# A change to a kernel

A Trainium2 kernel in Tile. Each change is traced through the code before it is run; then its result is given, and at the end why.

## The inputs

From the reference program:

~~~python
D_MODEL = 1024
BATCH = 1
SEQ = 256
DEPTH = 1
HEAD_DIM = 64
Q_BLOCK = 128
A_HEADS = 4
IDX_HEADS = 4
IDX_DIM = 32
DSA_TOPK = 256
B_HEADS = 4
N_NSA_KV = 6
CMP_BLOCK = 32
CMP_STRIDE = 16
CMP_HIDDEN = 256
SLC_BLOCK = 64
SLC_TOPN = 16
WINDOW = 512
FORCE_SCORE = 1e9
C_HEADS = 4
C_VDIM = 2 * HEAD_DIM
N_BUCKETS = 32
MAX_DISTANCE = 128
N_BIAS_HEADS = A_HEADS + B_HEADS + C_HEADS
N_EXPERTS = 32
TOP_K = 4
D_FF = D_MODEL
SWIGLU_LIMIT = 7.0
SWIGLU_ALPHA = 1.702
DN_ALPHA = (2 * DEPTH) ** 0.25
DN_BETA = (8 * DEPTH) ** -0.25
LN_EPS = 1e-5
A_W = A_HEADS * HEAD_DIM
B_W = B_HEADS * HEAD_DIM
C_W = C_HEADS * C_VDIM
IN_SIZES = (A_HEADS * HEAD_DIM, HEAD_DIM, HEAD_DIM,
            IDX_HEADS * IDX_DIM, IDX_DIM, IDX_HEADS,
            B_HEADS * HEAD_DIM, N_NSA_KV * HEAD_DIM, 3 * B_HEADS,
            C_HEADS * 2 * HEAD_DIM, C_HEADS * 2 * HEAD_DIM, C_W,
            3 * D_MODEL)
D_IN = sum(IN_SIZES)
kernel_name = "hybrid_dsa_nsa_diff_moe_deepnorm_adaln"
def setup_inputs(seed: int = 0) -> dict:
    key = jax.random.key(seed)
    ks = jax.random.split(key, 32)
    L, D = DEPTH, D_MODEL
    cmp_in = CMP_BLOCK * HEAD_DIM
    return {
        "x": _normal(ks[0], (BATCH, SEQ, D), 1.0),
        "c": _normal(ks[1], (BATCH, D), 1.0),
        "rel_bias": _normal(ks[2], (N_BUCKETS, N_BIAS_HEADS), 0.5),
        "mod_attn_w": _normal(ks[3], (L, D, 3 * D), 0.1 * D ** -0.5),
        "mod_attn_b": _normal(ks[4], (L, 3 * D), 0.02),
        "w_in": _normal(ks[5], (L, D, D_IN), D ** -0.5),
        "cmp_pos": _normal(ks[6], (L, 2, CMP_BLOCK, HEAD_DIM), 0.1),
        "cmp_w1": _normal(ks[7], (L, 2, cmp_in, CMP_HIDDEN), cmp_in ** -0.5),
        "cmp_w2": _normal(ks[8], (L, 2, CMP_HIDDEN, HEAD_DIM), CMP_HIDDEN ** -0.5),
        "diff_lambda": _normal(ks[9], (L, 4, HEAD_DIM), 0.1),
        "diff_norm_g": 1.0 + _normal(ks[10], (L, C_VDIM), 0.02),
        "w_branch_a": _normal(ks[11], (L, A_W, D), A_W ** -0.5),
        "w_branch_b": _normal(ks[12], (L, B_W, D), B_W ** -0.5),
        "w_branch_c": _normal(ks[13], (L, C_W, D), C_W ** -0.5),
        "w_out": _normal(ks[14], (L, D, D), DN_BETA * D ** -0.5),
        "ln1_g": 1.0 + _normal(ks[15], (L, D), 0.02),
        "ln1_b": _normal(ks[16], (L, D), 0.02),
        "mod_ffn_w": _normal(ks[17], (L, D, 3 * D), 0.1 * D ** -0.5),
        "mod_ffn_b": _normal(ks[18], (L, 3 * D), 0.02),
        "router_w": _normal(ks[19], (L, D, N_EXPERTS), D ** -0.5),
        "router_b": _normal(ks[20], (L, N_EXPERTS), 0.01),
        "exp_w_gu": _normal(ks[21], (L, N_EXPERTS, D, 2 * D_FF), D ** -0.5),
        "exp_b_gu": _normal(ks[22], (L, N_EXPERTS, 2 * D_FF), 0.02),
        "exp_w_down": _normal(ks[23], (L, N_EXPERTS, D_FF, D), DN_BETA * D_FF ** -0.5),
        "exp_b_down": _normal(ks[24], (L, N_EXPERTS, D), 0.02),
        "ln2_g": 1.0 + _normal(ks[25], (L, D), 0.02),
        "ln2_b": _normal(ks[26], (L, D), 0.02),
    }
def setup_inputs(seed=0):
    import zlib
    import numpy as np
    out = dict(_drawn_inputs(seed))
    spreads = {}
    factors = {'cmp_pos': 3.288,
     'diff_lambda': 5.356,
     'diff_norm_g': 6.158,
     'router_b': 4.155,
     'exp_b_gu': 8.0,
     'exp_b_down': 6.38,
     'ln2_g': 2.801,
     'ln2_b': 2.803}
    for name, (base, spread) in spreads.items():
        noise = np.random.default_rng([zlib.crc32(name.encode()), seed]).standard_normal(out[name].shape)
        drawn = base * np.exp(spread * noise) if base else spread * noise
        out[name] = __import__('jax').numpy.asarray(drawn.astype(out[name].dtype))
    for name, factor in factors.items():
        out[name] = (out[name] * factor).astype(out[name].dtype)
    return out
~~~

## The kernel

This version passes the check below. Parts that the changes do not touch are left out, as marked.

~~~python
import math
from contextlib import ExitStack
import numpy as np
import concourse.bass as bass
import concourse.tile as tile
from concourse import mybir
F32 = mybir.dt.float32
F32R = mybir.dt.float32r
I32 = mybir.dt.int32
AF = mybir.ActivationFunctionType
OP = mybir.AluOpType
AX = mybir.AxisListType
# ... lines 13 to 15 left out
LAM_INIT = 0.2
# ... lines 17 to 26 left out
def _constants():
    p = np.arange(128)[:, None]
    j = np.arange(128)[None, :]
    parts = [
# ... lines 31 to 45 left out
        ("row", p),
    ]
    at, arrays = 0, []
    for name, a in parts:
        a = np.asarray(a, np.float32)
        CONSTS[name] = (at, a.shape[1])
        at += a.shape[1]
        arrays.append(a)
# ... lines 54 to 65 left out
class Stream:
    def __init__(self, nc, pool, ahead):
        self.nc, self.pool, self.ahead = nc, pool, ahead
        self.todo, self.highs, self.lows, self.parts, self.at = [], 0, 0, {}, {}
        self.extra, self.phase = None, 0
    def raw(self, ap, n=2048):
        r = self.pool.tile([128, 2048], F32, tag="raw", name="raw", bufs=RAW_BUFS)
        self.nc.sync.dma_start(out=r[:, :n], in_=ap)
        return r
    def tile(self, tag, half=None):
        if self.extra is not None and (half - self.phase) % 7 < 3:
            return self.extra.tile([128, 1024], F32R, tag=tag + "2", name=tag, bufs=3)
        return self.pool.tile([128, 1024], F32R, tag=tag, name=tag, bufs=4)
    def add(self, key, get, n=2048):
        self.at[key] = len(self.todo)
        self.todo.append((key, get, n))
    def high(self, last):
        while self.highs <= min(last, 2 * len(self.todo) - 1):
            half = self.highs
            u, s = divmod(half, 2)
# ... lines 86 to 90 left out
            hi = self.tile("hi", half)
            self.nc.scalar.activation(hi[:, :m], src, AF.Copy)
            self.parts[half] = [src, hi, None, m]
            self.highs += 1
    def low(self, last):
        while self.lows <= min(last, self.highs - 1):
            part = self.parts[self.lows]
            src, hi, _, m = part
# ... lines 99 to 101 left out
    def ensure(self, half):
        while self.lows <= min(half, 2 * len(self.todo) - 1):
            self.high(self.lows)
            self.low(self.lows)
    def use(self, key, s):
# ... lines 107 to 109 left out
        _, hi, lo, m = self.parts.pop(h)
        return lambda a, w: (hi[:, a:a + w], lo[:, a:a + w])
def body(tc, A, taps=None):
    nc = tc.nc
    ctx = ExitStack()
    V, ACT, PE, POOL = nc.vector, nc.scalar, nc.tensor, nc.gpsimd
    with ctx:
        wp = ctx.enter_context(tc.tile_pool(name="w", bufs=1))
        cp = ctx.enter_context(tc.tile_pool(name="const", bufs=1))
        psp = ctx.enter_context(tc.tile_pool(name="ps", bufs=8, space=bass.MemoryType.PSUM))
        dp = ctx.enter_context(tc.tile_pool(name="dram", bufs=1, space=bass.MemoryType.DRAM))
        ctx.enter_context(tc.manual_schedule(engines={mybir.EngineType.PE, mybir.EngineType.SP, mybir.EngineType.Pool}))
        W = Stream(nc, wp, 3)
        def ps():
            return psp.tile([128, 512], F32, tag="b", name="b")
        def mm(out, x, w, start, stop, **kw):
            PE.matmul(out, x, w, start=start, stop=stop, skip_group_check=True, **kw)
        def mm3(out, w, xh, xl, start, stop):
            mm(out, w[0], xh, start, False)
            mm(out, w[1], xh, False, False)
            mm(out, w[0], xl, False, stop)
        def mm3b(out, xh, xl, w, start, stop):
            mm(out, xh, w[0], start, False)
            mm(out, xh, w[1], False, False)
            mm(out, xl, w[0], False, stop)
        cst = cp.tile([128, A["cst"].shape[1]], F32, name="cst")
        def C(name, rows=128):
            at, n = CONSTS[name]
            return cst[:rows, at:at + n]
        eps = cp.tile([128, 1], F32, name="eps")
        V.memset(eps, EPS)
        scol = cp.tile([128, 8], F32, name="scol")
        pp = cp.tile([128, 2, 64], F32, name="pp")
        cnt = cp.tile([128, 32], F32, name="cnt")
        def s8(shape, name, dt=F32):
            return cp.tile(shape, dt, tag="s8", name=name, bufs=6)
        g2d = dp.tile([1, D], F32, name="g2d")
        modd = dp.tile([2, D], F32, name="modd")
        p1 = ExitStack()
# ... lines 149 to 157 stand in the diff
                return q.tile(list(shape), F32, tag="s15", name=name, bufs=9)
            def sm(name, shape):
                return q.tile(list(shape), F32, name=name)
            mb = sm("mb", (128, 16))
            POOL.dma_start(out=mb, in_=A["moda_b"])
            crow = s4("crow")
            nc.sync.dma_start(out=crow, in_=A["crow"].partition_broadcast(128))
            xT = s8([128, 8, S], "xT")
            moda = {0: W.raw(A["moda"][0])}
            nc.sync.dma_start(out=xT[:, 0:2], in_=A["xT"][:, 0:2])
            wg1 = {0: W.raw(A["wg1"][0], 1504)}
            srow = s4("srow")
            ACT.activation(srow, crow, AF.Tanh, scale=0.5)
            V.scalar_tensor_tensor(srow, srow, 1.0, crow, op0=OP.add, op1=OP.mult)
            tab = sm("tab", (33, 12))
            onehot = s15("onehot", (33, 384))
            pos = sm("pos", (128, 2, 16))
            w2 = s2("w2", (128, 2, 2, 2, 64))
            dl = s1("dl", (128, 256))
            gC = sm("gC", (128, 128))
            rw = s1("rw", (128, 8, 32))
            rb = sm("rb", (32, 1))
            POOL.memset(tab, 1.0)
            def small_loads():
                nc.sync.dma_start(out=ccol, in_=A["ccol"])
                nc.sync.dma_start(out=cst, in_=A["cst"])
                nc.sync.dma_start(out=tab[0:32], in_=A["rel"])
                nc.sync.dma_start(out=onehot, in_=A["onehot"])
                nc.sync.dma_start(out=pos, in_=A["cpos"])
                for dup in range(2):
                    nc.sync.dma_start(out=w2[:, :, :, dup], in_=A["cw2"])
                nc.sync.dma_start(out=dl, in_=A["dlam"].partition_broadcast(128))
                nc.sync.dma_start(out=gC, in_=A["dnorm"].partition_broadcast(128))
                nc.sync.dma_start(out=rw, in_=A["rw"])
                nc.sync.dma_start(out=rb, in_=A["rb"])
            ccol = sm("ccol", (128, 8))
            mod = sm("mod", (128, 16))
            sc1 = sm("sc1", (128, 8))
            hh = s8([128, 8, S], "hh", F32R)
            hl = s8([128, 8, S], "hl", F32R)
            g1 = [ps() for _ in range(7)]
            g1w = {}
            def g1_prepare(k):
                r = moda.pop(k) if k in moda else W.raw(A["moda"][k])
                w = wg1.pop(k) if k in wg1 else W.raw(A["wg1"][k], 1504)
# ... lines 203 to 206 left out
                junk = s4("junk")
                for s in (1, 0):
                    V.tensor_tensor_reduce(out=junk, in0=r[:, s * D:(s + 1) * D], in1=srow, scale=0.5,
                                           scalar=mb[:, s * 8 + k:s * 8 + k + 1], op0=OP.mult, op1=OP.add,
                                           accum_out=mod[:, s * 8 + k:s * 8 + k + 1])
                V.tensor_scalar(sc1[:, k:k + 1], mod[:, 8 + k:9 + k], 1.0, None, op0=OP.add)
                ht = s1("ht", (128, S))
                ACT.activation(ht, xT[:, k], AF.Identity, scale=sc1[:, k:k + 1], bias=mod[:, k:k + 1])
                ACT.activation(hh[:, k], ht, AF.Copy)
                V.tensor_sub(hl[:, k], ht, hh[:, k].bitcast(F32))
                for half, pieces in enumerate((
                    ((0, 896, w[:, 0:896], None),),
                    ((0, 384, w[:, 896:1280], None),
                     (384, 512, w[:, None, 1280:1312].to_broadcast([128, 4, 32]), "p (c e) -> p c e"),
                     (512, 896, w[:, 1312:1504].rearrange("p (c e) -> p c e", c=3)[:, :, None, :]
                      .to_broadcast([128, 3, 2, 64]), "p (c r e) -> p c r e")),
                )):
                    hi, lo = W.tile("hi"), W.tile("lo")
                    def view(t, a, b, how):
                        if how is None:
                            return t[:, a:b]
                        return t[:, a:b].rearrange(how, e=src.shape[-1], c=src.shape[1])
                    for a, b, src, how in pieces:
                        ACT.activation(view(hi, a, b, how), src, AF.Copy)
                    for a, b, src, how in pieces:
                        V.tensor_sub(view(lo, a, b, how), src, view(hi.bitcast(F32), a, b, how))
                    g1w[k, half] = (hi, lo)
            def g1_multiply(k):
                for half in range(2):
                    hi, lo = g1w.pop((k, half))
                    for n in range(7):
                        blk = 7 * half + n
                        o = g1[blk // 2][:, (blk % 2) * 256:(blk % 2) * 256 + 256]
                        c = slice(n * 128, (n + 1) * 128)
                        mm3(o, (hi[:, c], lo[:, c]), hh[:, k], hl[:, k], k == 0 and blk % 2 == 0, k == 7)
            g1_prepare(0)
            for k in range(8):
                if k < 7:
                    g1_prepare(k + 1)
                g1_multiply(k)
            ACT.activation(scol, ccol, AF.Tanh, scale=0.5)
            V.scalar_tensor_tensor(scol, scol, 1.0, ccol, op0=OP.add, op1=OP.mult)
            V.tensor_scalar(scol, scol, 0.5, None, op0=OP.mult)
            W.add("u0", lambda: A["wu0"], 1664)
            SEQ = (("c", 0), ("cmp", 0), ("c", 1), ("cmp", 1), ("cmp", 2), ("c", 2), ("cmp", 3), ("c", 3))
            for name, u in SEQ:
                if name == "c":
                    W.add(("c", u), lambda u=u: A["wck"][u] if u < 2 else A["wcv"][u - 2])
                else:
                    W.add(("cmp", u), lambda u=u: A["cw1"][u // 2, u % 2])
            for u in range(12):
                W.add(("mg", u), lambda u=u: A["wmg"][u])
            for name, u in (("br", 0), ("br", 1), ("out", 0), ("br", 2), ("out", 1), ("br", 3), ("out", 2), ("out", 3)):
                W.add((name, u), lambda name=name, u=u: A["w" + name][u])
            W.ensure(2)
            qT = s8([128, 8, S], "qT")
            kT = s4("kT", (128, 3, S))
            ix = s2("ix", (128, 2, S))
            kvt = s1("kvt", (128, S))
            def bank(i):
                return g1[i].rearrange("p (a t) -> p a t", a=2)
            ACT.activation(ix[:, 0], g1[0][:, 0:256], AF.Copy)
            V.tensor_copy(ix[:, 1], g1[5][:, 0:256])
            ACT.activation(qT[:, 0], g1[0][:, 256:512], AF.Copy, scale=0.125)
            V.tensor_copy(kT[:, 0], g1[5][:, 256:512])
            V.tensor_scalar(qT[:, 7], g1[4][:, 0:256], 0.125, None, op0=OP.mult)
            ACT.activation(kvt, g1[4][:, 256:512], AF.Copy)
            ACT.activation(qT[:, 1:3], bank(1), AF.Copy, scale=0.125)
            V.tensor_copy(kT[:, 1:3], bank(6))
            ACT.activation(qT[:, 3:5], bank(2), AF.Copy, scale=0.125)
            ACT.activation(qT[:, 5:7], bank(3), AF.Copy, scale=0.125)
            vpad = s4("vpad", (128, 2, 448))
            POOL.memset(vpad, 0.0)
            iw = sm("iw", (128, 2, 4))
            bg = sm("bg", (128, 2, 4, 3))
            bb = [ps(), ps()]
            for s in range(2):
# ... lines 284 to 300 left out
            def bias_tile(f):
                t = s4("bias", (128, 4, 256))
# ... lines 303 to 305 left out
            for i in range(2):
# ... lines 307 to 309 left out
                ACT.activation(bg[:, i], bb[i][:, 196:208].rearrange("p (h c) -> p h c", h=4), AF.Tanh, scale=0.5)
# ... lines 311 to 313 left out
            for h in range(4):
                b = ps()
                rows = slice(32 * h, 32 * h + 32)
                mm(b[:, 0:128], ix[rows, 0, 0:128], ix[rows, 1, 0:128], True, True, tile_position=(32 * h, 0))
                mm(b[:, 128:384], ix[rows, 0, 128:256], ix[rows, 1, :], True, True, tile_position=(32 * h, 0))
                t = s15("isc")
                ACT.activation(t, b[:, 0:384], AF.Relu, scale=32 ** -0.5)
                isc.append(t)
# ... lines 322 to 330 left out
            m8 = [sm(f"m8{i}", (128, 8)) for i in range(2)]
            def take(rounds):
                for _ in range(rounds):
                    for i, wk in enumerate((work[:, 0:128], work[:, 128:384])):
                        V.max(out=m8[i], in_=wk)
                    for i, wk in enumerate((work[:, 0:128], work[:, 128:384])):
                        V.match_replace(out=wk, in_to_replace=m8[i], in_values=wk, imm_value=TAKEN)
            blks = []
            for j in range(2):
                blk, bs = s1("blk", (128, 16, 16)), s2("bs", (128, 16, 2, 16), F32R)
                V.memset(blk, 0.0)
                for odd in range(2):
                    rows = slice(64 * odd, 64 * odd + 64)
                    a = (kvt if odd == j else sw)[rows, odd:odd + 1]
                    a = bass.AP(tensor=a.tensor, offset=a.offset, ap=[list(a.ap[0]), [2, 16], [16, 15]])
                    V.tensor_tensor(blk[rows, :, 0:15], a, pos[rows, j, :, None].to_broadcast([64, 16, 15]), OP.add)
                ACT.activation(bs[:, :, 0], blk, AF.Copy)
                V.tensor_sub(bs[:, :, 1], blk, bs[:, :, 0].bitcast(F32))
                blks.append(bs)
            hb = ps()
            def compress(u):
                j, kh = divmod(u, 2)
                for s in range(2):
                    w = W.use(("cmp", u), s)
                    for k4 in range(4):
                        x = blks[j][:, 8 * kh + 4 * s + k4].rearrange("p r n -> p (r n)")
                        for n, part in enumerate(w(k4 * 256, 256)):
                            mm(hb[:32, j * 256:j * 256 + 256], x, part, u + s + k4 + n == 0,
                               (kh, s, k4, n) == (1, 1, 3, 1))
            ckT = s4("ckT", (128, 4, S))
            bk = [ps(), ps()]
            cv = s4("cv", (128, 2, 512))
# ... lines 363 to 393 left out
            hp = s2("hp", (32, 512))
            hid = sm("hid", (128, 2, 2, 16))
            chp = []
            def compressed_0():
                chp.append(ps())
# ... lines 399 to 401 left out
            gx = sm("gx", (128, 4, 15))
            gt = sm("gt", (128, 4, 15))
            hidv = s1("hidv", (128, 2, 4, 32))
            POOL.memset(hidv, 0.0)
            vc = s1("vc", (128, 2, 128))
            POOL.memset(vc, 0.0)
            Pc = s1("Pc", (128, 2, 4, 32))
            POOL.memset(Pc, 0.0)
            kc = sm("kc", (128, 16))
            cm = sm("cm", (128, 2, 4))
            cs = sm("cs", (128, 2, 4))
            PcT = s1("PcT", (128, S))
            P3 = Pc[:, :, :, 0:15].rearrange("p i h n -> p (i h) n")
            def compressed_1():
# ... lines 416 to 419 left out
                ACT.activation(gt, gt, AF.Tanh, scale=math.sqrt(2.0 / math.pi))
# ... lines 421 to 436 left out
            def compressed_4():
                for e in range(2):
                    b = ps()
                    rows = slice(64 * e, 64 * e + 64)
                    for i in range(2):
                        for pr in range(2):
                            mm(b[:, i * 32 + pr * 16:i * 32 + pr * 16 + 15], qT[rows, 2 + pr, i * 128:(i + 1) * 128],
                               kc[rows, 0:15], True, True, tile_position=(64 * e, 0))
# ... lines 445 to 450 left out
                V.tensor_tensor(P3, P3, cm.rearrange("p i h -> p (i h)")[:, :, None].to_broadcast([128, 8, 15]),
                                OP.subtract)
                ACT.activation(P3, P3, AF.Exp)
# ... lines 454 to 462 left out
                    PE.transpose(b[:, i * 128:(i + 1) * 128], Pc[:, i].rearrange("p h n -> p (h n)"), C("ident"))
                ACT.activation(PcT, b[:, 0:256], AF.Copy)
            for name, u in SEQ:
                if name == "cmp":
                    compress(u)
                else:
                    (keys if u < 2 else values)(u % 2)
            for i in range(2):
                ACT.activation(cv[:, i], bb[i], AF.Copy)
            V.tensor_scalar(work, work, TAKEN / 2, NEG, op0=OP.is_gt, op1=OP.mult)
            tg = {}
            tgx = s8([128, 4, 512], "tgx")
            gbank = {}
            def gate_half(u, s):
                w = W.use(("mg", u), s)
                if s == 0:
                    gbank[u] = ps()
                b = gbank[u]
                for blk in range(2):
                    for k4 in range(4):
                        k = 4 * s + k4
                        mm3(b[:, blk * 256:blk * 256 + 256], w(k4 * 256 + blk * 128, 128), hh[:, k], hl[:, k],
                            k == 0 and blk == 0, k == 7)
            def gate_out(u):
                t = tgx[:, u] if u < 4 else s2("tg")
                ACT.activation(t, gbank.pop(u), AF.Tanh, scale=0.5)
                tg[u // 3, u % 3] = t
            R = {}
            def mod_row(r0, bias_row, done):
                state = {}
                def begin():
# ... lines 494 to 501 stand in the diff
                                           state["a"], op0=OP.mult, op1=OP.add)
                def total():
                    for n in range(2):
# ... lines 505 to 511 stand in the diff
                return t
            def g1h_done(b, c):
                if c.start == 0:
                    R["g1h"] = s4("g1h")
# ... lines 516 to 524 stand in the diff
                if c.start == 0:
                    R["g2"] = s4("g2")
# ... lines 527 to 534 stand in the diff
            SIDES = ((0, LEFT), (1, RIGHT))
            lam = sm("lam", (128, 2))
            dj = sm("dj", (128, 64))
            def lam_begin():
                for e in range(2):
                    V.tensor_tensor_reduce(out=dj, in0=dl[:, e * 128:e * 128 + 64],
                                           in1=dl[:, e * 128 + 64:e * 128 + 128],
                                           scale=1.0, scalar=0.0, op0=OP.mult, op1=OP.add, accum_out=lam[:, e:e + 1])
                ACT.activation(lam, lam, AF.Exp)
            def lam_end():
                V.scalar_tensor_tensor(lam[:, 0:1], lam[:, 0:1], -1.0, lam[:, 1:2], op0=OP.mult, op1=OP.add)
                V.tensor_scalar(lam[:, 0:1], lam[:, 0:1], LAM_INIT, None, op0=OP.subtract)
                V.tensor_scalar(gC, gC, 1.0 - LAM_INIT, None, op0=OP.mult)
            class Map:
                def __init__(self, qb, base, kt, bt):
                    self.qb, self.base, self.kt, self.bt = qb, base, kt, bt
                def scores(self):
                    self.b = ps()
                    rows = slice(self.base, self.base + 64)
                    for i, a in SIDES:
                        mm(self.b[:, a], qT[rows, self.qb, i * 128:(i + 1) * 128], self.kt[rows, 0:128 * (i + 1)],
                           True, True, tile_position=(self.base, 0))
                def exps(self):
                    self.P = s15("P")
                    self.sm = q.tile([128, 2], F32, tag="sm", name="sm", bufs=6)
                    self.nm = q.tile([128, 2], F32, tag="nm", name="nm", bufs=6)
                    bt = self.bt()
                    for i, a in SIDES:
                        V.tensor_tensor_reduce(out=self.P[:, a], in0=self.b[:, a], in1=bt[i], scale=-1.0, scalar=-NEG,
                                               op0=OP.add, op1=OP.min, accum_out=self.nm[:, i:i + 1])
                        ACT.activation(self.P[:, a], self.P[:, a], AF.Exp, bias=self.nm[:, i:i + 1], scale=-1.0,
                                       accum_out=self.sm[:, i:i + 1])
                def weigh(self):
                    V.reciprocal(self.sm, self.sm)
                    self.factor()
                def factor(self):
                    for i, a in SIDES:
                        POOL.tensor_scalar(self.P[:, a], self.P[:, a], self.sm[:, i:i + 1], None, op0=OP.mult)
                def transposes(self):
                    b = ps()
                    for j in range(3):
                        PE.transpose(b[:, j * 128:(j + 1) * 128], self.P[:, j * 128:(j + 1) * 128], C("ident"))
                    self.PT = s15("PT")
                    ACT.activation(self.PT, b[:, :384], AF.Copy)
            class PairMap(Map):
                def __init__(self, qb, e, kt, bt, v, o, first, last, gate, k):
                    super().__init__(qb, 64 * e, kt, bt)
                    self.e, self.v, self.o, self.first, self.last, self.gate, self.k = e, v, o, first, last, gate, k
                def factor(self):
                    if self.gate is not None:
                        V.tensor_mul(self.sm, self.sm, self.gate)
# ... lines 586 to 607 left out
            class Second(Map):
# ... lines 609 to 611 left out
                def factor(self):
                    V.tensor_scalar(self.sm, self.sm, lam[:, 0:1], None, op0=OP.mult)
                    for i, a in SIDES:
                        V.scalar_tensor_tensor(self.P[:, a], self.P[:, a], self.sm[:, i:i + 1], self.other.P[:, a],
# ... lines 616 to 619 left out
                    c = slice(self.h * 128, (self.h + 1) * 128)
                    mm(oc[0][:, c], self.PT[:, 0:128], cv[:, 0, c], True, True)
                    mm(oc[1][:, c], self.PT[:, 128:256], cv[:, 0, c], True, False)
                    mm(oc[1][:, c], self.PT[:, 256:384], cv[:, 1, c], False, True)
                def finish(self):
                    pass
            bias = {1: bias_tile(1), 0: bias_tile(0)}
            combined = {}
            def combine(h):
                cb = s15("cb")
                POOL.tensor_tensor(cb[:, LEFT], bias[0][:, h, 128:256], work[:, LEFT], OP.add)
                POOL.tensor_tensor(cb[:, RIGHT], bias[0][:, h, 0:256], work[:, RIGHT], OP.add)
                combined[h] = cb
            def plain(f, h):
                return lambda: (bias[f][:, h, 128:256], bias[f][:, h, 0:256])
            def chosen(h):
                return lambda: (combined[h][:, LEFT], combined[h][:, RIGHT])
            maps, before = [], {}
            for pr in range(2):
                o = {}
                for n, (v, e) in enumerate(((1, 0), (1, 1), (2, 0), (2, 1))):
                    maps.append(PairMap(2 + pr, e, kT[:, v], plain(1, 2 * pr + e), v, o, n == 0, n == 3,
                                        bg[:, :, 2 * pr + e, v], 2 + pr))
            for pr in range(2):
                o = {}
                for e in range(2):
                    maps.append(PairMap(pr, e, kT[:, 0], chosen(2 * pr + e), 0, o, e == 0, e == 1, None, pr))
            for h in range(4):
                f = First(4 + h, 0, ckT[:, h], plain(2, h))
                maps += [f, Second(f, h, 4 + h, 64, ckT[:, h], plain(2, h))]
            before.setdefault(1, []).append(compressed_3)
            before.setdefault(3, []).append(compressed_4)
            before.setdefault(4, []).append(compressed_5)
            before.setdefault(5, []).append(compressed_6)
            before.setdefault(3, []).append(lam_begin)
            before.setdefault(4, []).append(lam_end)
            for h in range(4):
                before.setdefault(6 + h, []).append(lambda h=h: combine(h))
            before.setdefault(9, []).append(lambda: bias.__setitem__(2, bias_tile(2)))
            halves = [(u, s) for u in range(12) for s in range(2)]
            n_maps = len(maps)
            pending = None
            def step_of(step):
                nonlocal pending
                for f in before.get(step, []):
                    f()
                if 0 <= step - 1 < n_maps:
                    maps[step - 1].weigh()
                if halves:
                    W.ensure(2 * W.at["mg", halves[0][0]] + halves[0][1] + W.ahead)
                if step < n_maps:
                    maps[step].scores()
                    maps[step].exps()
                if 0 <= step - 2 < n_maps:
                    maps[step - 2].transposes()
                if 0 <= step - 3 < n_maps:
                    maps[step - 3].product()
                if pending is not None:
                    gate_out(pending)
                    pending = None
                if 0 <= step - 4 < n_maps:
                    maps[step - 4].finish()
                if halves:
                    u, s = halves.pop(0)
# ... lines 684 to 692 stand in the diff
            ss = sm("ss", (128, 2, 4))
            sj = sm("sj", (128, 128))
            for i in range(2):
                for h in range(4):
                    ACT.activation(sj, oc[i][:, h * 128:(h + 1) * 128], AF.Square, accum_out=ss[:, i, h:h + 1])
            ACT.activation(ss, ss, AF.Sqrt, bias=eps[:], scale=1.0 / 128)
            V.reciprocal(ss, ss)
            on = [s2("on"), s2("on")]
            def rest(n):
                nonlocal pending
                for _ in range(n):
                    if pending is not None:
                        gate_out(pending)
                        pending = None
                    if halves:
                        u, s = halves.pop(0)
# ... lines 709 to 716 stand in the diff
                    c = slice(h * 128, (h + 1) * 128)
                    V.scalar_tensor_tensor(on[i][:, c], oc[i][:, c], ss[:, i, h:h + 1], gC, op0=OP.mult, op1=OP.mult)
            rest(1)
            for i in range(2):
                b = ps()
                for h in range(4):
                    PE.transpose(b[:, h * 128:(h + 1) * 128], on[i][:, h * 128:(h + 1) * 128], C("ident"))
                b3 = b.rearrange("p (h t) -> p h t", h=4)
                t = slice(i * 128, (i + 1) * 128)
                ACT.activation(oh[:, 4:8, t], b3, AF.Copy)
                V.tensor_sub(ol[:, 4:8, t], b3, oh[:, 4:8, t].bitcast(F32))
            rest(len(halves))
            rest(1)
            for u in range(12):
                W.add((0, u), lambda u=u: A["wexp"][0, u])
            yb, mt = {}, {}
            def branches(dq):
                banks = [ps(), ps(), ps()]
                for s in range(2):
                    w = W.use(("br", dq), s)
                    for g, (k0, k1) in enumerate(((0, 2), (2, 4), (4, 8))):
                        for blk in range(2):
                            for k in range(max(k0, 4 * s), min(k1, 4 * s + 4)):
                                mm3(banks[g][:, blk * 256:blk * 256 + 256], w((k - 4 * s) * 256 + blk * 128, 128),
                                    oh[:, k], ol[:, k], k == k0 and blk == 0, k == k1 - 1)
                yb[dq] = banks
            def merge(dq):
                m = s2("m")
                for g in range(3):
                    t, b = tg[dq, g], yb[dq][g]
                    V.scalar_tensor_tensor(m if g == 0 else t, t, 1.0, b, op0=OP.add, op1=OP.mult)
                    if g:
                        V.tensor_add(m, m, t)
                mh = s2("mh", (128, 2, S), F32R)
                ml = s2("ml", (128, 2, S), F32R)
# ... lines 752 to 754 left out
                mt[dq] = (mh, ml)
            yo = []
            def output(dq):
                if dq == 0:
                    yo.extend([[ps(), ps()], [ps(), ps()]])
                mh, ml = mt[dq]
                w = [W.use(("out", dq), s) for s in range(2)]
                for i in range(2):
                    t = slice(i * 128, (i + 1) * 128)
                    for n in range(2):
                        for k2 in range(2):
                            mm3b(yo[i][n], mh[:, k2, t], ml[:, k2, t], w[k2](n * 512, 512),
                                 dq == 0 and k2 == 0, dq == 3 and k2 == 1)
            branches(0)
            rest(2)
            merge(0)
            branches(1)
            rest(2)
            output(0)
            merge(1)
            for dq in range(2, 4):
                branches(dq)
                rest(2)
                output(dq - 1)
                merge(dq)
            rest(len(rowtasks))
            lgp = ps()
            cols = sm("cols", (128, 2, 8))
            rwg = s1("rwg", (128, 8, 32))
            bgr = s8([64, 2048], "bgr")
            bgu = s8([64, 2048], "bgu", F32R)
# ... lines 786 to 791 stand in the diff
            for n, t in enumerate((R["G2"], R["B2"])):
                POOL.dma_start(out=modd[n:n + 1], in_=t[0:1])
            POOL.dma_start(out=cols, in_=modd.rearrange("n (k p) -> p n k", p=128))
            W.ahead = 1
            output(3)
            for k in range(8):
                mm(lgp[:32, 256:257], rw[:, k], cols[:, 1, k:k + 1], k == 0, k == 7)
            ctx.enter_context(tc.manual_schedule(engines={mybir.EngineType.DVE, mybir.EngineType.Activation}))
            xnT = s8([128, 8, S], "xnT")
            h2 = s8([128, 2, D], "h2")
            x1 = s8([128, 2, D], "x1")
            lgT = s1("lgT", (32, S))
            lgb = ps()
            lg = lgb[:, 0:64].rearrange("p (i e) -> p i e", i=2)
            st, mv, rs = ([sm(f"{n}{i}", (128, w)) for i in range(2)] for n, w in (("st", 12), ("mv", 2), ("rs", 2)))
            halves = (slice(0, 512), slice(512, 1024))
            def add(i, n):
                r, c = x1[:, i], halves[n]
                V.tensor_mul(r[:, c], yo[i][n], R["g1h"][:, c])
                V.scalar_tensor_tensor(r[:, c], xr[i][:, c], ALPHA, r[:, c], op0=OP.mult, op1=OP.add)
                V.bn_stats(out=st[i][:, n * 6:n * 6 + 6], in_=r[:, c])
            def spread(i):
                V.bn_aggr(out=mv[i], in_=st[i])
                ACT.activation(rs[i][:, 0:1], mv[i][:, 1:2], AF.Sqrt, bias=eps[:])
            def norm(i):
                V.reciprocal(rs[i][:, 0:1], rs[i][:, 0:1])
                V.scalar_tensor_tensor(rs[i][:, 1:2], mv[i][:, 0:1], -1.0, rs[i][:, 0:1], op0=OP.mult, op1=OP.mult)
                for c in halves:
                    ACT.activation(xr[i][:, c], x1[:, i, c], AF.Identity, bias=rs[i][:, 1:2], scale=rs[i][:, 0:1])
            def modulate(i):
                V.tensor_mul(h2[:, i], xr[i], R["G2"])
                V.tensor_add(h2[:, i], h2[:, i], R["B2"])
# ... lines 824 to 859 left out
            for i in range(2):
                POOL.tensor_tensor(x1[:, i], xr[i], R["ln1g"], OP.mult)
                POOL.tensor_tensor(x1[:, i], x1[:, i], R["ln1b"], OP.add)
            def warm(n):
                z = ps()
                for _ in range(n):
                    mm(z[:, 0:128], C("ident"), C("ident"), True, True)
            warm(8)
            v8 = sm("v8", (128, 2, 8))
            gt4, eq4, pre, mask = (sm(n, (128, 2, 32)) for n in ("gt4", "eq4", "pre", "mask"))
            left = sm("left", (128, 2))
            ex = sm("ex", (128, 2, 32))
            es = sm("es", (128, 2))
# ... lines 873 to 875 left out
            V.tensor_tensor(ex, lg, v8[:, :, 0:1].to_broadcast([128, 2, 32]), OP.subtract)
            ACT.activation(ex, ex, AF.Exp)
# ... lines 878 to 900 left out
        mp = ctx.enter_context(tc.tile_pool(name="moe", bufs=1))
        W.extra, W.phase = mp, W.highs
        def t2k(name, bufs, dt=F32):
            return mp.tile([128, 512], dt, tag=name, name=name, bufs=bufs)
# ... lines 905 to 908 left out
        def at(table, t, f):
            table.setdefault(t, []).append(f)
        def run(table, t):
            for f in table.pop(t, []):
                f()
        class Group:
# ... lines 915 to 918 left out
            def choose(self, engine=POOL):
                w, n = self.wide is not None, self.narrow is not None
                self.X = self.X or (s8([128, 8, 256], "X0", F32R),
                                    mp.tile([128, 8, 128], F32R, tag="X1", name="X1", bufs=2))
                self.sel = mp.tile([128, 2, 256], F32R, tag="sel", name="sel", bufs=2)
                self.selT = mp.tile([128, 2, 256], F32R, tag="selT", name="selT", bufs=2)
                self.wsl = mp.tile([128, 2], F32, tag="wsl", name="wsl", bufs=2)
# ... lines 926 to 959 left out
            def weights(self, t):
                n = len(self.cols)
                b = ps()
                for s, p in enumerate(self.cols):
# ... lines 964 to 976 left out
            def plan(self, t, gathers, rest):
                at(side, t, self.choose)
                for n, x in enumerate(gathers):
# ... lines 980 to 983 left out
        class Expert:
# ... lines 985 to 988 left out
            def step(self, h):
# ... lines 990 to 1026 left out
            def gate(self, f, v, width, t):
                gm, th = self.gm[f], self.th[f] = t2k("gm", 2), t2k("th", 2)
                def begin():
                    V.tensor_scalar(gm[:, :width], v, 7.0, None, op0=OP.min)
                    ACT.activation(th[:, :width], gm[:, :width], AF.Tanh, scale=0.851)
                at(side, t, begin)
# ... lines 1033 to 1079 left out
            def leave(self, n):
# ... lines 1081 to 1083 left out
                at(side, t, lambda: ACT.activation(yh, y, AF.Copy, scale=wsl))
                at(side, t + 1, lambda: V.scalar_tensor_tensor(yl, y, wsl, yh.bitcast(F32), op0=OP.mult,
                                                               op1=OP.subtract))
# ... lines 1087 to 1094 left out
        def sweep(experts, total, base):
            for t in range(total + 2):
# ... lines 1097 to 1101 left out
                if t < total:
                    experts[t // 24].step(t % 24)
# ... lines 1104 to 1138 left out
        def sort_1():
            V.scalar_tensor_tensor(key, cnt, 32.0, C("key"), op0=OP.mult, op1=OP.add)
            V.scalar_tensor_tensor(kj, key, 1.0, C("id32"), op0=OP.mult, op1=OP.mult, accum_out=kcol[:, 0:1])
            V.scalar_tensor_tensor(kj, key, kcol[:, 0:1], C("ones")[:, 0:32], op0=OP.is_gt, op1=OP.mult,
                                   accum_out=kcol[:, 1:2])
# ... lines 1144 to 1147 left out
        def sort_2():
            b = ps()
            mm(b[0:1, 0:32], C("row", 32), perm[0:32], True, True)
# ... lines 1151 to 1157 left out
        def sort_3():
            for s in range(2):
                b = ps()
                rows = slice(32 * s, 32 * s + 32)
                for i in range(2):
                    mm(b[:, i * 32:i * 32 + 32], ppT[rows, i * 128:(i + 1) * 128], perm[rows], True, True,
# ... lines 1164 to 1187 left out
        for G in groups[1:]:
            if G.wide is not None:
                places.append((G, G.wide, True))
            if G.narrow is not None:
                places.append((G, G.narrow, False))
        experts = []
        for n, (G, p, wide) in enumerate(places):
# ... lines 1195 to 1197 left out
            experts.append(Expert(G, p, p, wide, col.to_broadcast([64, 128]), 24 * n))
        for n, (G, p, wide) in enumerate(places):
# ... lines 1200 to 1209 left out
        nc.sync.dma_start(out=lng, in_=A["rows"][6].partition_broadcast(128))
        nc.sync.dma_start(out=lnb, in_=A["rows"][7].partition_broadcast(128))
# ... lines 1212 to 1222 left out
        rr = [W.pool.tile([128, 2048], F32, tag="raw", name="raw", bufs=RAW_BUFS)[:, :D] for _ in range(2)]
        st, mv, rs = ([mp.tile([128, w], F32, tag=t, name=t, bufs=2) for _ in range(2)]
# ... lines 1225 to 1240 left out
        for c in halves:
            r = rr[0][:, c]
            ACT.activation(r, r, AF.Identity, bias=rs[0][:, 1:2], scale=rs[0][:, 0:1])
# ... lines 1244 to 1248 left out
        for n, c in enumerate(halves):
            r = rr[1][:, c]
            V.scalar_tensor_tensor(r, r, mv[1][:, 0:1], lng[:, c], op0=OP.subtract, op1=OP.mult)
# ... lines 1252 to 1254 left out
def layouts(inp):
# ... lines 1256 to 1270 left out
    o["rows"] = c(np.stack([f["mod_attn_b"][0, 2048:], bf[:1024], bf[1024:2048], bf[2048:],
                            f["ln1_g"][0], f["ln1_b"][0], f["ln2_g"][0], f["ln2_b"][0]]))
    o["bias0"] = np.zeros((4, 128, D), np.float32)
    o["bias0"][:, 0] = o["rows"][:4]
    w = f["w_in"][0]
    at = np.cumsum([0, 256, 64, 64, 128, 32, 4, 256, 384, 12, 512, 512, 512, 3072])
# ... lines 1277 to 1279 left out
    def kmaj(a):
        return a.reshape(-1, 128, a.shape[1]).transpose(1, 0, 2).reshape(128, -1)
# ... lines 1282 to 1305 left out
def kernel(**inputs):
# ... lines 1307 to 1311 left out
    for name, a in layouts(inputs).items():
        arrays[f"in_{name}"] = a
        aps[name] = nc.dram_tensor(f"in_{name}", a.shape, mybir.dt.from_np(a.dtype), kind="ExternalInput").ap()
# ... lines 1315 to 1319 left out
~~~

## The check

Each version is built for the chip and then run in the instruction-level simulator with its race detector on. The run must end, and the outputs must be finite and agree with the reference within bounds. A version can fail by a data race, a semaphore race, a deadlock, NaN or inf, wrong values, a read of memory that it has not written, or a refusal by the build. The simulator fills memory that was never written with NaN and refuses most reads of bytes that still belong to an earlier tile. Tile gives a tile its slot at its first write; tiles of one tag take their slots in the order in which the code first writes them, while other ready work may be reordered; a deadlock over slots is found when the kernel is built. The race detector takes semaphore waits and drains, with what follows from them, as order. Queue order serves between TensorE's matmuls and transposes, except in the row-tile case below; on another engine it does not order a compute instruction's write after an earlier compute instruction's read, whatever the distance. It also counts as data races, when nothing orders them, two engines on one PSUM bank and 32-partition quadrant, reads included; two matmuls from different row tiles of one tiling mode into one bank and quadrant; and two Pool instructions in which different Q7 cores both read or both write the same 16 partitions, the cores being counted from each operand's start partition. A wait on an engine's compute instruction covers its earlier compute instructions. Most reads of SBUF or PSUM bytes last written under another tensor's name are refused, padding included.

## Change 1, to the kernel above

~~~diff
--- before.py
+++ after.py
@@ -149,9 +149,9 @@
         with p1:
             q = p1.enter_context(tc.tile_pool(name="p1", bufs=1))
             def s4(name, shape=(128, D)):
-                return q.tile(list(shape), F32, tag="s4", name=name, bufs=8)
+                return q.tile(list(shape), F32, tag="s4", name=name, bufs=9)
             def s2(name, shape=(128, 512), dt=F32):
-                return q.tile(list(shape), dt, tag="s2", name=name, bufs=11)
+                return q.tile(list(shape), dt, tag="s2", name=name, bufs=10)
             def s1(name, shape):
                 return q.tile(list(shape), F32, tag="s1", name=name, bufs=7)
             def s15(name, shape=(128, 384)):
@@ -494,8 +494,6 @@
                     state["a"] = s4("acc")
                     nc.sync.dma_start(out=state["a"], in_=A["bias0"][bias_row])
                 def half(n):
-                    if n == 0:
-                        begin()
                     if n % 2 == 0:
                         state["r"] = W.raw(A["modg"][r0 + n // 2])
                     V.scalar_tensor_tensor(state["a"], state["r"][:, (n % 2) * D:(n % 2 + 1) * D], scol[:, n:n + 1],
@@ -505,7 +503,7 @@
                         b = ps()
                         mm(b, C("ones"), state["a"][:, n * 512:(n + 1) * 512], True, True)
                         done(b, slice(n * 512, (n + 1) * 512))
-                return [lambda n=n: half(n) for n in range(8)] + [total]
+                return begin, half, total
             def row(i):
                 t = s4("row")
                 POOL.dma_start(out=t, in_=A["rows"][i].partition_broadcast(128))
@@ -516,9 +514,9 @@
                 V.tensor_scalar(R["g1h"][:, c], b, 1.0, 0.5, op0=OP.add, op1=OP.mult)
             def scale_done(b, c):
                 if c.start == 0:
-                    R["G2"], R["B2"], R["ln1g"], R["ln1b"] = s4("G2"), s4("B2"), row(4), row(5)
-                V.scalar_tensor_tensor(R["G2"][:, c], b, 1.0, R["ln1g"][:, c], op0=OP.add, op1=OP.mult)
-                V.scalar_tensor_tensor(R["B2"][:, c], b, 1.0, R["ln1b"][:, c], op0=OP.add, op1=OP.mult)
+                    R["G2"], R["B2"] = row(4), row(5)
+                for t in (R["G2"], R["B2"]):
+                    V.scalar_tensor_tensor(t[:, c], b, 1.0, t[:, c], op0=OP.add, op1=OP.mult)
             def shift_done(b, c):
                 V.tensor_add(R["B2"][:, c], b, R["B2"][:, c])
             def gate2_done(b, c):
@@ -527,8 +525,21 @@
                 V.tensor_scalar(R["g2"][:, c], b, 1.0, None, op0=OP.add)
                 if c.start:
                     POOL.dma_start(out=g2d, in_=R["g2"][0:1])
-            rowtasks = (mod_row(12, 3, gate2_done) + mod_row(0, 0, g1h_done) + mod_row(8, 2, scale_done)
-                        + mod_row(4, 1, shift_done))
+            rows = [mod_row(12, 3, gate2_done), mod_row(0, 0, g1h_done), mod_row(8, 2, scale_done),
+                    mod_row(4, 1, shift_done)]
+            rowtasks = []
+            for a, (begin, half, total) in enumerate(rows):
+                for n in range(8):
+                    rowtasks.append([lambda half=half, n=n: half(n)])
+            for a, (begin, half, total) in enumerate(rows):
+                rowtasks[max(8 * a - 4, 0)].insert(0, begin)
+                if 8 * a + 7 + 1 < 32:
+                    rowtasks[8 * a + 7 + 1].append(total)
+                else:
+                    rowtasks.append([total])
+            def row_task():
+                for f in rowtasks.pop(0) if rowtasks else []:
+                    f()
             oh = s8([128, 8, S], "oh", F32R)
             ol = s8([128, 8, S], "ol", F32R)
             LEFT, RIGHT = slice(0, 128), slice(128, 384)
@@ -684,9 +695,8 @@
                     gate_half(u, s)
                     if s == 1:
                         pending = u
-                for _ in range(1):
-                    if rowtasks:
-                        rowtasks.pop(0)()
+                for _ in range(1 + (step % 3 == 0)):
+                    row_task()
             with tc.manual_schedule(engines={mybir.EngineType.DVE, mybir.EngineType.Activation}):
                 for step in range(n_maps + 4):
                     step_of(step)
@@ -709,8 +719,7 @@
                         gate_half(u, s)
                         if s == 1:
                             pending = u
-                    if rowtasks:
-                        rowtasks.pop(0)()
+                    row_task()
             rest(1)
             for i in range(2):
                 for h in range(4):
@@ -786,6 +795,7 @@
             for s in range(2):
                 POOL.dma_start(out=bgr[32 * s:32 * s + 32, :], in_=A["bgu"])
             ACT.activation(bgu, bgr, AF.Copy)
+            R["ln1g"], R["ln1b"] = row(4), row(5)
             xr = [s4("xr") for _ in range(2)]
             for i in range(2):
                 POOL.dma_start(out=xr[i], in_=A["x"][i])
~~~

### Trace

1. The diff, hunk by hunk.
 - Pool tags: `s4` goes from 8 to 9 slots of 4096 B, and `s2` from 11 to 10 slots of 2048 B.
 - `mod_row`: `half` no longer calls `begin`, and the function returns `begin, half, total`.
 - `scale_done`: `G2` and `B2` become `row(4)` and `row(5)` and are scaled in place. `ln1g` and `ln1b` are not made here any more.
 - `rowtasks`: now a list of lists, with `begin` placed early, `total` placed late, and a `row_task` helper.
 - `step_of`: runs `1 + (step % 3 == 0)` row tasks. `rest` calls `row_task()`.
 - Before `xr`: `R["ln1g"], R["ln1b"] = row(4), row(5)`.

2. Space. The net change is +4096 − 2048 = +2048 B per partition in pool `p1`. The total cannot be formed from the printed lines, so nothing follows from it.

3. The schedule of row tasks. The four rows give 32 `half` entries. `begin` goes into entries 0, 4, 12 and 20, always at position 0. `total` goes onto entries 8, 16 and 24, and the last one is appended as entry 32.
 - Step 0 runs entries 0 and 1, step 1 runs 2, step 2 runs 3, step 3 runs 4 and 5, step 6 runs 8 and 9.
 - Step 12 runs 16 and 17, step 18 runs 24 and 25, step 23 runs 31, since 24 + 8 = 32 entries are consumed by then.
 - `rest(1)` runs entry 32.
 Each `begin` precedes its first `half` (entry 4 before entry 8, 12 before 16, 20 before 24), and each `total` follows half 7. `state` is per row. Row 2's `total` (entry 24) precedes row 3's (entry 32), so `shift_done` finds `R["B2"]` scaled. The order of values holds.

4. Do the in-place operands compute the same numbers? `V.scalar_tensor_tensor(t[:, c], b, 1.0, t[:, c], ...)` gives (scale + 1)·ln1g and (scale + 1)·ln1b. `b` is the only PSUM input, which VectorE permits, and input and output are the same bytes element for element. The POOL DMA writes each tile before VectorE reads it, with Tile's semaphore between. `ln1g` and `ln1b` are reloaded before `POOL.tensor_tensor(x1[:, i], xr[i], R["ln1g"], OP.mult)`. This closes.

5. Does tag `s4` fit in 9 slots? Visible long-lived tiles on entering step 0 are `kT`, `vpad`, two `bias`, `ckT` and `cv`: 6.
 - Step 0: acc of row 0 makes 7. Step 3: acc of row 1 makes 8.
 - Step 6: `total` of row 0 opens `g2` while acc 0 is still read: 9, exactly the count.
 - Step 9: `bias_tile(2)` takes a place left by bias 1 (last read by the map of step 7) or by acc 0, and acc 2 follows. With `kT`, `vpad`, `bias0`, `ckT`, `cv` and acc 1 that is 8, plus `g2` until its DMA ends.
 - Step 12: `g1h`; `kT` and bias 0 are finished. Step 15: acc 3 makes 7 (`ckT`, `cv`, bias 2, acc 2, `g1h`, acc 3, and `vpad` at most).
 - Step 18: `G2`, `B2` beside `ckT`, `cv`, bias 2, acc 2, acc 3, `g1h` make 8.
 - Tail: `g1h`, `G2`, `B2`, `ln1g`, `ln1b` and two `xr` make 7.
 No overflow on the printed lines; some allocations may sit in omitted lines.

6. Does tag `s2` fit in 10 slots? The printed users are `w2`, `ix`, two `bs`, `hp`, `tg`, two `on`, and in each merge `m`, `mh`, `ml`. For `tg`, `t = tgx[:, u] if u < 4 else s2("tg")`, so u = 4 to 11 take 8 slots of `s2`. The gate halves number 24, one popped in each of 24 steps, so `gate_half(11, 1)` falls in step 23 and its `gate_out` in the first `rest(1)`. All 8 tiles are written before `branches(0)`.

7. When do those 8 go free? `merge(dq)` reads `tg[dq, g]`, and `tg[u // 3, u % 3]` maps u = 0, 1, 2 to dq 0, u = 3, 4, 5 to dq 1. `merge(0)` therefore reads only `tgx` tiles. The first `s2` gate tile, u = 4, is `tg[1, 1]`, read in `merge(1)`. All 8 are held throughout `merge(0)`.

8. `on` before that: two tiles beside 8 `tg` make 10, which fits. They are read by the transposes before `branches(0)` and then released.

9. `merge(0)` in slots: `m = s2("m")` is slot 9, `mh = s2("mh", (128, 2, S), F32R)` slot 10, and `ml = s2("ml", ...)` would be slot 11. The bytes agree: 2·256·4 = 2048. The fill of `mh` and `ml` stands in omitted lines 752 to 754. Could `m` be released before `ml` is written? `mh` and `ml` are consumed by `mm3b(yo[i][n], mh[:, k2, t], ml[:, k2, t], ...)` as the high and low parts, as with `oh` and `ol`. The low part is the difference of the value and its rounded copy, so its first write must read both `m` and `mh`. `m` cannot be released ahead of that write. `mh` stays until `output(0)`, which also needs `ml`.

10. Can another order supply the slot? A release of a `tg` tile needs `merge(1)`. There `V.tensor_add(m, m, t)` reads u = 4 and u = 5 into the second `m`, which is a later `s2` tile. Tiles of one tag are first written in code order, so that `m` must come after `ml` of `merge(0)`. The `tg` tiles of dq 2 and 3 come later still. The cycle is: `ml` waits for a slot, every slot waits for `merge(0)` or `merge(1)` to finish, and both wait for `ml`. With the earlier 11 slots the sum 8 + 3 fitted exactly. Reordering DVE or ACT work cannot break it.

11. Remaining places. `row_task()` on an empty list does nothing. `rest(len(rowtasks))` after the merges sees an empty list. Neither raises a new hazard.

12. Weighing. Row-task order, in-place scaling and the `s4` count close on the printed lines. The `s2` count needs 11 live tiles in `merge(0)` against 10 slots, and it holds on every schedule, so slot allocation at build time is forecast to end in a deadlock. The residual doubt is the three omitted merge lines.

Verdict before the run: it deadlocks (chance of passing: 4 in 100).

### Result

The version deadlocked.

~~~text
DeadlockException: Deadlock detected!
Tile ml_2599 (needed by I-2601, InstTensorTensor from kernel.py::763) is waiting for a slot of tag 's2' of pool 'p1' (bufs=10); all of that tag's slots are held by m_2592, mh_2598, tg_1810, tg_1920, tg_2035, tg_2143, tg_2244, tg_2350, tg_2425, tg_2501.
Tile hi_2673 (needed by I-2674, InstActivation from kernel.py::92) is waiting for a slot of tag 'hi' (without tag= or offset=, a tile's tag is its name) of pool 'w' (bufs=4); all of that tag's slots are held by hi_2564, hi_2605, hi_2635, hi_2667.
Tile raw_3124 (needed by I-3125, InstDMACopy from kernel.py::73) is waiting for a slot of tag 'raw' (without tag= or offset=, a tile's tag is its name) of pool 'w' (bufs=5); all of that tag's slots are held by raw_2671, raw_2742, raw_2776, raw_2847, raw_2881.
If the tiles on a line above must be live at the same time, raise bufs= for their tag or give some of them another tag.
  line 1326, in kernel: with _tile.TileContext(nc) as tc:
~~~

## Trying a fix

Steps 6 to 10 found this: ml_2599 waits while m_2592, mh_2598 and eight tg tiles hold all 10 slots of s2. A repair must supply one place in merge; m can use the idle s4 slots, which keeps both new counts.

~~~diff
--- before.py
+++ after.py
@@ -751,5 +751,5 @@
                 yb[dq] = banks
             def merge(dq):
-                m = s2("m")
+                m = s4("m", (128, 512))
                 for g in range(3):
                     t, b = tg[dq, g], yb[dq][g]
~~~

In merge(0), s2 then holds eight tg tiles, mh and ml: exactly 10. In merge(1) the two `V.tensor_add(m, m, t)` read u = 4 and u = 5 for the last time before its mh and ml are first written, which frees two places. Tag s4 holds g1h, G2 and B2 there, so m fits its 9 slots, and the tail count of seven leaves room. No bytes are added. Remaining risks are s4 tiles on left-out lines and a race or wrong value later in the kernel that the deadlock hid. Chance of passing: 87 in 100.

The patched version passed the check.

The run confirms that one tile fewer on `s2` lets the build finish and the values agree; it does not test the other hunks alone, and the patched version was not run on a chip. The patch cures the fault for the check. It keeps both new slot counts and gives up only spare room in `s4` during the merges. Raising `s2` back to 11 slots would be another place to mend if 2048 B more per partition were free, which the printed lines do not show.

## Why change 1 failed

The rule that decides the case, from the check's text and the message, is that a tile waits for a slot of its tag until a holder is released, and tiles of one tag are first written in code order. Before the change, 11 slots of `s2` gave each tile of the first merge a place of its own, so none of its writes had to wait for a later merge.

On a chip. The build stops while the instructions are being ordered, so no program exists and nothing reaches a chip.

The trace in hindsight. Steps 6, 7 and 9 decided it, and step 10 gave the reason no order helps; these hold, except for one clause of step 10. It says that every slot waits for `merge(0)` or `merge(1)`, but six of the eight `tg` tiles (u = 6 to 11) wait for `merge(2)` or `merge(3)`. Those merges write their own `s2` tiles after `ml` in code order, so the deadlock stands. Step 9 rested on left-out lines for the fill of `ml`; the reported `InstTensorTensor` agrees with the guess. The `s4` count of step 5 partly rested on left-out lines; the message names no `s4` tile, and the patched version keeps 9 `s4` slots and places `m` there as well.

To carry over. When a change lowers a tag's `bufs`, count the tiles of that tag live together at its fullest point, and check whether the next release needs a tile that is itself waiting for a slot.
